# A change to a kernel

A Trainium2 kernel in raw Bass. Each change is traced through the code before it is run; then its result is given, and at the end why.

## The inputs

From the reference program:

~~~python
D_MODEL = 1024
BATCH = 1
SEQ = 256
DEPTH = 1
D_MIX = D_MODEL
D_ATT = D_MIX // 2
ATT_HEAD_DIM = 64
ATT_HEADS = D_ATT // ATT_HEAD_DIM
D_MLSTM = D_MIX - D_ATT
MLSTM_HEADS = 4
MLSTM_HEAD_DIM = D_MLSTM // MLSTM_HEADS
IN_WIDTH = 3 * D_ATT + 4 * D_MLSTM + 2 * MLSTM_HEADS
MOBA_BLOCK = 256
MOBA_TOPK = 3
MOBA_Q_CHUNK = 32
ROPE_THETA = 10000.0
MLSTM_CHUNK = 128
CONV_WIDTH = 4
N_GROUPS = 4
EXPERTS_PER_GROUP = 8
N_EXPERTS = N_GROUPS * EXPERTS_PER_GROUP
TOP_K_EXPERTS = 2
D_EXPERT = 512
MOE_BLOCK_ROWS = 256
NORM_EPS = 1e-6
NEG_INF = -1e30
DEPTH_2 = 2
N_MIXERS = 2
GRID_W = 64
Q_BLOCK = 128
EPS = 1e-6
A_HEAD_DIM = 64
A_N_HEADS = D_MODEL // (2 * A_HEAD_DIM)
A_ROT = A_HEAD_DIM // 4
ROPE_THETA_1D = 500000.0
B_HEAD_DIM = 128
B_N_HEADS = D_MODEL // B_HEAD_DIM
B_N_KV = max(1, B_N_HEADS // 4)
B_GROUP = B_N_HEADS // B_N_KV
ROPE_THETA_AXIAL = 10000.0
D_FF = -(-8 * D_MODEL // (3 * 256)) * 256
N_A_LAYERS = (DEPTH_2 + 1) // 2
N_B_LAYERS = DEPTH_2 // 2
def setup_inputs(seed=0):
    out = dict(first_inputs(seed))
    for name, value in second_inputs(seed + 1).items():
        if name != "x":
            out[name + "_2"] = value
    return out
def setup_inputs(seed=0):
    import zlib
    import numpy as np
    out = dict(_drawn_inputs(seed))
    spreads = {}
    factors = {'norm1_g': 8.0,
     'conv_b': 8.0,
     'attn_out_g': 8.0,
     'mlstm_out_g': 8.0,
     'norm2_g': 5.324,
     'b_rg': 8.0,
     'b_re': 8.0,
     'norm_f_g': 2.743,
     'ada_b_2': 3.591,
     'norm1_g_2': 8.0,
     'norm2_g_2': 7.206,
     'a_lam_k1_2': 4.352,
     'a_lam_q2_2': 64.0,
     'a_lam_k2_2': 200.0,
     'a_subln_g_2': 8.0,
     'b_qnorm_g_2': 8.0,
     'b_knorm_g_2': 8.0,
     'final_g_2': 7.179}
    for name, (base, spread) in spreads.items():
        noise = np.random.default_rng([zlib.crc32(name.encode()), seed]).standard_normal(out[name].shape)
        drawn = base * np.exp(spread * noise) if base else spread * noise
        out[name] = jnp.asarray(drawn.astype(out[name].dtype))
    for name, factor in factors.items():
        out[name] = (out[name] * factor).astype(out[name].dtype)
    return out
~~~

## The kernel

This version passes the check below. Parts that the changes do not touch are left out, as marked.

~~~python
import numpy as np
import concourse.bass as bass
from concourse import mybir
from contextlib import ExitStack
F32 = mybir.dt.float32
F32R = mybir.dt.float32r
I32 = mybir.dt.int32
U32 = mybir.dt.uint32
ALU = mybir.AluOpType
ACT = mybir.ActivationFunctionType
AX = mybir.AxisListType
D = 1024
NK = 8
EPS = 1e-6
RING = 4
NSP = 4
WB = 4096
WORK = 24448
UNIT = 4096
# ... lines 20 to 32 left out
C_MG = C_AG + 4
# ... lines 34 to 37 left out
U_ADA, U_IN, U_OUT, U_AQKV, U_AWO, U_BQKV, U_BWO, U_FIN, U_FOUT = 0, 36, 43, 45, 51, 53, 56, 58, 80
K_ID, K_ONE = 0, 128
# ... lines 40 to 42 left out
def constants():
# ... lines 44 to 68 left out
    src = np.concatenate([-np.sin(ar), np.sin(ar), -np.sin(ac), np.sin(ac)], 1)
# ... lines 70 to 76 left out
class Rec:
    def __init__(self, sem, step, marked=False):
        self.sem, self.step, self.marked, self.value = sem, step, marked, 0
class Queue:
    def __init__(self, eng, sem, gsem):
        self.eng, self.sems, self.g = eng, (sem, gsem), 0
        self.ops = []
        self.cur = self.ops
    def wait(self, recs):
# ... lines 86 to 93 left out
    def dma(self, sem, out, in_, after=()):
        self.wait(after)
        r = Rec(sem, 16, True)
        self.cur.append(("op", self.eng.dma_start, (out, in_), {}, r))
        return r
def count(ops, at):
    for o in ops:
        if o[0] == "op" and o[4].marked:
            r = o[4]
            at[r.sem.name] = at.get(r.sem.name, 0) + r.step
            r.value = at[r.sem.name]
        elif o[0] == "if":
            count(o[3], at)
def emit(q, ops, seen):
    for o in ops:
        if o[0] == "wait":
            r = o[1]
            if seen.get(r.sem.name, 0) < r.value:
                q.eng.wait_ge(r.sem, r.value)
                seen[r.sem.name] = r.value
        elif o[0] == "op":
            ins = o[1](*o[2], **o[3])
            if o[4].marked:
                ins.then_inc(o[4].sem, o[4].step)
# ... lines 118 to 122 left out
class Banks:
    def __init__(self, banks):
        self.b = banks
        self.free = [(i, []) for i in range(len(banks))]
    def take(self):
        i, recs = self.free.pop(0)
        return i, self.b[i], recs
    def give(self, i, recs):
        self.free.append((i, list(recs)))
def program(nc, t, dbg=None):
    vt, sc, te, sy, gp = nc.vector, nc.scalar, nc.tensor, nc.sync, nc.gpsimd
    ctx = ExitStack()
    with ctx:
        def sb(name, shape, dt=F32):
            return ctx.enter_context(nc.sbuf_tensor(name, shape, dt))
        def sem(name):
            return ctx.enter_context(nc.semaphore(name))
        V = Queue(vt, sem("v_done"), sem("v_guard"))
        A = Queue(sc, sem("a_done"), sem("a_guard"))
        T = Queue(te, sem("t_done"), sem("t_guard"))
        S = Queue(sy, sem("s_done"), sem("s_guard"))
# ... lines 144 to 150 stand in the diff
        cst = sb("cst", [128, KN])
        w40 = sb("w40", [128, NK, 40])
        wgt = sb("wgt", [128, NK, 8])
# ... lines 154 to 164 left out
        with nc.sbuf_tensor("mem", [128, WB + WORK], F32) as mem:
            pass
        memr = sb("memr", [128, WB + WORK], F32R)
        sp = memr[:, 0:WB].rearrange("p (z a n) -> p z a n", z=NSP, a=2)
        xT = x[:, :, :]
        PB = Banks([ctx.enter_context(nc.psum_tensor(f"ps{i}", [128, 512], F32)) for i in range(8)])
        ident = cst[:, K_ID:K_ID + 128]
# ... lines 172 to 183 left out
        def span(o, *shape):
            n = int(np.prod(shape))
            assert o + n <= WORK
            return shaped(mem[:, WB + o:WB + o + n], shape)
        def region(o, n=8):
            return shaped(memr[:, WB + o:WB + o + 256 * n], (n, 256))
        def bc(ap, shape, axis):
            return ap.unsqueeze(axis).to_broadcast(shape)
        s_ext = sem("s_ext")
        s_out = sem("s_out")
        ld_cols = S.dma(sem("s_cols"), cols[:, :], t["cols"])
        ld_c1 = S.dma(sem("s_c1"), cst[:, 0:256], t["cst1"])
        ld_x = A.dma(sem("s_x"), x[:, :, :], t["x"])
        s_ld2 = sem("s_ld2")
# ... lines 198 to 211 left out
        def mixed(*seq):
            for u, n in seq:
                packed(u, whole[:n])
        ada = lambda i, n: (U_ADA + 12 * i + n, 0)
        mixed(ada(0, 0), ada(0, 2), (U_IN + 3, 8), ada(0, 1), ada(0, 3), (U_IN + 4, 8), ada(0, 4), (U_IN + 6, 8), ada(0, 5),
              (U_IN + 5, 8), ada(0, 6), (U_IN, 8), ada(0, 7), (U_IN + 1, 8), (U_IN + 2, 8), ada(0, 8), ada(1, 0), (U_OUT, 8),
              ada(0, 9), ada(1, 1), (U_OUT + 1, 8), ada(0, 10), ada(0, 11), ada(1, 2), ada(1, 3))
        for e in range(32):
# ... lines 220 to 227 stand in the diff
            mixed(*[(U_FIN + 11 * i + n, 8) for n in range(11)],
                  *[(U_FOUT + 6 * i + n, 8 if n < 5 else 4) for n in range(6)])
# ... lines 230 to 237 stand in the diff
                return
            state["load"] += 1
            state["recs"][n] = S.dma(ringsem[slot], slots[slot][:, 0:units[n].shape[1]], units[n], after=after)
            state["slot"][n] = slot
# ... lines 242 to 245 left out
        def unit(view):
            n = next_unit(state["use"])
            state["use"] = n + 1
            s = slots[state["slot"][n]]
            v = {"cols": lambda: s.rearrange("p (k n) -> p k n", k=8),
                 "rows": lambda: s.rearrange("p (k n) -> p k n", k=4)}[view]()
# ... lines 252 to 258 stand in the diff
        sp_free = [[] for _ in range(NSP)]
        sp_rec = [None] * NSP
        side = []
        def stage():
            while not st["hold"] and st["made"] < len(slabs) and st["made"] < st["used"] + NSP:
                n, j = slabs[st["made"]]
                if n not in state["recs"]:
                    return
                z = st["made"] % NSP
                st["made"] += 1
                src = slots[state["slot"][n]][:, 512 * j:512 * j + 512]
                r = A(sc.activation, sp[:, z, 0, :], src, ACT.Copy, after=[state["recs"][n]] + sp_free[z])
                sp_rec[z] = V(vt.tensor_tensor, sp[:, z, 1, :], src, sp[:, z, 0, :], ALU.subtract, after=[r])
                if j == dense[n][-1]:
                    load_unit(state["slot"][n], [sp_rec[z]])
# ... lines 274 to 285 left out
        for slot in range(RING):
# ... lines 287 to 289 left out
        def mm(out, lhsT, rhs, start, stop, after=(), **kw):
            return T(te.matmul, out, lhsT, rhs, start=start, stop=stop, after=after, **kw)
        tables = [None]
        def use_tables(name):
            if tables[0] != name:
                tables[0] = name
                A(sc.preload_act_table_set, name)
        LOG_EXP, SILU = "natural_log_exp_and_others", "silu_and_others"
# ... lines 298 to 315 left out
        ada_rec = {}
# ... lines 317 to 319 left out
        def ada_mm(i, n):
            w, ld = unit("cols")
            src = csb[:, 0 if i == 0 else 1, :, :]
            b, ps, fr = PB.take()
            for k in range(8):
                j = k % 4
                r = mm(ps[32 * j:32 * j + 32, :], src[:, k, :], w[:, k, :], k < 4, k >= 4,
                       after=([ld, cs_r[0 if i == 0 else 1]] + fr) if k == 0 else ())
            release(r)
            ada_made.append((i, n, b, ps, r))
# ... lines 330 to 337 left out
        def ada_unit(i, n):
            if len(ada_open) == 2:
                ada_close()
            ada_mm(i, n)
            ada_copy()
# ... lines 343 to 359 left out
        def make_am(i, half, gcol, lo=0, hi=2):
# ... lines 361 to 367 left out
        def mm3(out, a, b, start, stop, after=()):
# ... lines 369 to 371 left out
        def project(x2, x_r, evac, order=tuple(range(8))):
# ... lines 373 to 411 left out
        ones = cst[:, K_ONE:K_ONE + 128]
# ... lines 413 to 420 left out
        h2_free = []
        class Norm:
# ... lines 423 to 431 left out
            def fold(self, after=()):
                src, free, r = self.todo.pop(0)
# ... lines 434 to 447 left out
        def modulate_x(i, half, rB_r, x_r, hooks={}, scale=None, plain=False, recs=None):
            held, frees = None, list(h2_free)
            recs = {} if recs is None else recs
# ... lines 451 to 486 left out
        def fold_out(a2, a_r, ks, i, half, x_r, norm=None):
# ... lines 488 to 515 left out
        def turn(src, src_r, dst, after, out, waits=0, n=4, scale=1.0):
            for _ in range(waits):
                yield
            for c2 in range(0, n, 2):
# ... lines 520 to 524 left out
                p3 = ps[:, :].rearrange("p (a b) -> p a b", a=2)
# ... lines 526 to 547 left out
        x_r = {c: ld_x for c in range(8)}
# ... lines 549 to 614 left out
        def conv_copy(u, bk, r):
            outs = []
            for m2 in range(2):
                b, ps, _ = bk[m2]
# ... lines 619 to 658 left out
        def gate_rows(rg):
            b, ps, fr = PB.take()
            for g in range(2):
                for tt in range(2):
                    r = T(te.transpose, ps[0:4, 256 * g + 128 * tt:256 * g + 128 * tt + 128], gtok[:, tt, 4 * g:4 * g + 4],
                          ident, after=fr + [rg])
            r1 = V(vt.tensor_scalar, rw[:, IG, :], ps[0:4, 0:256], bg[:, 0:1], None, ALU.add, after=[r, ld_rows])
# ... lines 666 to 706 left out
        def mlstm():
# ... lines 708 to 737 left out
            for c in range(2):
# ... lines 739 to 786 left out
                rs = [V(vt.scalar_tensor_tensor, out=kmt[:, h, :], in0=kmt[:, h, :], scalar=cols[:, C_MG + h:C_MG + h + 1],
# ... lines 788 to 799 left out
        def attention_first():
# ... lines 801 to 826 left out
            def turn_e(h):
                z, y = h % 2, h % 3
                b, ps, fr = PB.take()
                for j, a in enumerate((0, 256, 128)):
                    r = T(te.transpose, ps[:, 128 * j:128 * j + 128], eS[:, y, a:a + 128], ident, after=fr + mid[h])
                e_fr[y] = [r]
                mid[h] = A(sc.activation, eT[:, z, :], ps[:, 0:384], ACT.Copy, after=[r] + t_fr[z] + start)
                PB.give(b, [mid[h]])
            def values(h):
                ch, base, z = h // 2, 64 * (h % 2), h % 2
                if h % 2 == 0:
                    ob[ch] = PB.take()
                b, ps, fr = ob[ch]
                mm(ps[base:base + 64, 0:256], va[:, 0, 64 * h:64 * h + 64], eT[:, z, 0:256], True, False,
# ... lines 841 to 846 stand in the diff
            def finish(ch):
                b, ps, r, rq = ob[ch]
                z, u = ch % 2, ch % 3
                b2, p2, fr = PB.take()
                r2 = mm(p2[:, 0:256], cst[:, K_BD:K_BD + 128], sq[:, ch, :], True, True, after=fr + [rq])
                sq_free[ch] = [r2]
                r2 = A(sc.activation, oB[:, z, :], p2[:, 0:256], ACT.Ln, bias=EPS, scale=1.0 / 64, after=[r2] + o_fr[z] + start)
# ... lines 854 to 859 left out
                ra = A(sc.activation, c2_[0][:, ch, :], uu[:, u, :], ACT.Copy, after=[r])
                c_r[ch] = [V(vt.tensor_tensor, c2_[1][:, ch, :], uu[:, u, :], c2_[0][:, ch, :], ALU.subtract, after=[ra])]
                uu_free[u] = c_r[ch]
            for s_ in range(12):
                if s_ < 8:
# ... lines 865 to 875 left out
        for _ in conv_step:
# ... lines 877 to 909 left out
        def rope_unit(store, dst, recs, scale):
            rec = []
            def ev(tt, ps, dep):
                X = ps[:, :].rearrange("p (h a n) -> p h a n", h=8, a=2)
                d, m = store[:, tt, :], mb_[:, tt, :].rearrange("p (h a n) -> p h a n", h=8, a=2)
                V(vt.tensor_tensor, d.rearrange("p (h n) -> p h n", h=8), ps[:, :].rearrange("p (h n) -> p h n", h=8),
                  bc(cc[:, tt, :], [128, 8, 64], 1), ALU.mult, after=dep + rope_r)
                r1 = V(vt.tensor_tensor, m[:, :, 0, :], X[:, :, 1, :], bc(ssn[:, tt, 0:32], [128, 8, 32], 1), ALU.mult,
                       after=rope_fr[tt])
                r2 = V(vt.tensor_tensor, m[:, :, 1, :], X[:, :, 0, :], bc(ssn[:, tt, 32:64], [128, 8, 32], 1), ALU.mult)
                rec.append(V(vt.tensor_tensor, d, d, mb_[:, tt, :], ALU.add, after=[r1, r2]))
                rope_fr[tt] = [rec[-1]]
                return r2
            last = project(h2, h2_r, ev)[1]
            side.append(turn(store, rec, dst, [], recs, 2, 4, scale))
            return last
        rope_fr = [[], []]
        rope_unit(qst, qT, qt_r, 0.125)
        ada_unit(0, 7)
        rope_unit(kst, kT, kt_r, 1.0)
        vr, h_last = project(h2, h2_r, lambda tt, ps, dep: A(sc.activation, va[:, tt, :], ps[:, :], ACT.Copy, after=dep))
        va_r += vr
        load_unit(RING, [h_last])
# ... lines 933 to 938 stand in the diff
        side.append(paced(at_, [0] * 8))
        wo1, _ = fold_out(c2_, c_r, (4, 5, 6, 7), 0, 0, x_r)
# ... lines 941 to 968 stand in the diff
        for k in range(8):
            for tt in range(2):
                r = mm(ps[:, 40 * tt:40 * tt + 40], hT[:, k, 128 * tt:128 * tt + 128], w40[:, k, :], k == 0 and tt == 0,
                       k == 7 and tt == 1, after=fr + [h_r[k], ld_rows])
        lg_r = V(vt.tensor_tensor, lg, ps[:, 0:80].rearrange("p (t n) -> p t n", t=2),
                 bc(rows[:, R_BR:R_BR + 40], [128, 2, 40], 1), ALU.add, after=[r, ld_rows])
        PB.give(b, [lg_r])
        xr = []
        for tt in range(2):
            for c4 in range(2):
                b, ps, fr = PB.take()
                for c in range(4):
                    r = T(te.transpose, ps[:, 128 * c:128 * c + 128], hT[:, 4 * c4 + c, 128 * tt:128 * tt + 128], ident, after=fr)
                xr.append(A(sc.activation, xn[:, tt, 512 * c4:512 * c4 + 512], ps[:, :], ACT.Copy, after=[r] + free_a))
                PB.give(b, [xr[-1]])
        hT_last = r
        ada_close(True)
        ada_unit(1, 2)
# ... lines 987 to 995 left out
        for tt in range(2):
            r1 = V(vt.max, mx8[:, tt, :], lg[:, tt, 0:8], after=[lg_r])
# ... lines 998 to 1006 left out
        for tt in range(2):
            r1 = V(vt.max, ml8[:, tt, :], es8[:, tt, :], after=[r])
            rr.append(V(vt.max_index, idx[:, tt, :], ml8[:, tt, :], es8[:, tt, :], after=[r1]))
        e2d = eif.rearrange("p (t n) -> p t n", t=2)
        r = V(vt.tensor_copy, e2d, idx[:, :, 0:2], after=rr)
        eif_r = V(vt.scalar_tensor_tensor, out=e2d, in0=bc(gif, [128, 2, 2], 2), scalar=8.0, in1=e2d,
                  op0=ALU.mult, op1=ALU.add, after=[r])
        oh = cmp[:, 0:4, :].rearrange("p (t s) n -> p t s n", t=2)
        r = V(vt.tensor_tensor, cmp[:, 0:4, :], bc(iota, [128, 4, 32], 1), bc(eif, [128, 4, 32], 2), ALU.is_equal,
              after=[eif_r] + free_a)
        msk = cmp[:, 4:6, :]
        msk_r = V(vt.tensor_tensor, msk, oh[:, :, 0, :], oh[:, :, 1, :], ALU.add, after=[r])
        b, ps, fr = PB.take()
        um = cst[:, K_U:K_U + 128]
        mm(ps[:, 0:32], um, msk[:, 0, :], True, True, after=fr + [msk_r])
        mm(ps[:, 32:64], um, msk[:, 1, :], True, False)
        mm(ps[:, 32:64], ones, msk[:, 0, :], False, True)
        mm(ps[:, 64:96], ones, msk[:, 0, :], True, False)
        r = mm(ps[:, 64:96], ones, msk[:, 1, :], False, True)
        ada_unit(1, 3)
        ada_close(True)
        iop = sm(32)
# ... lines 1029 to 1057 stand in the diff
                   op0=ALU.is_gt, op1=ALU.add, after=[r2])
        PB.give(b, [r2])
        ntot = sc8[:, 18:19]
        r2 = V(vt.tensor_reduce, ntot, extra, AX.X, ALU.add, after=[r2])
        n_r = V(vt.tensor_copy, nreg[0:1, 0:1], ntot[0:1, :], after=[r2])
        xgT_free = [[], []]
# ... lines 1064 to 1071 stand in the diff
                for c in range(4):
# ... lines 1073 to 1080 stand in the diff
                    o = V(vt.tensor_copy, d, p3, after=[r] + xgT_free[z])
# ... lines 1082 to 1087 stand in the diff
            a = silu(hb[0:64, z, :], ps[0:64, 0:256], [r] + h_free[z])
            a = V(vt.tensor_tensor, hh[0:64, z, :], hb[0:64, z, :], ps[64:128, 0:256], ALU.mult, after=[a])
            PB.give(b, [a])
            b2, p2, fr = PB.take()
            for c in range(2):
                r2 = T(te.transpose, p2[:, 64 * c:64 * c + 64], hh[0:64, z, 128 * c:128 * c + 128],
                       cst[0:64, K_ID:K_ID + 64], after=fr + [a])
            h_free[z] = [r2]
            a = A(sc.activation, hTe[:, z, :, :], p2[:, 0:128].rearrange("p (c n) -> p c n", c=2), ACT.Copy,
                  after=[r2] + hTe_free[z])
            PB.give(b2, [a])
            return a
        def y_out(q, zy, ps, r):
            ev = []
            for j in range(4):
                dst = Yb[32 * q:32 * q + 32, zy, 256 * j:256 * j + 256]
                src = ps[32 * j:32 * j + 32, 0:256]
                if j % 2:
                    ev.append(A(sc.activation, dst, src, ACT.Copy, after=[r] + Y_free[zy]))
                else:
                    ev.append(V(vt.tensor_copy, dst, src, after=[r] + Y_free[zy]))
            return ev
        def scatter(g, zy, deps, first, last):
            if first:
# ... lines 1112 to 1136 stand in the diff
        ww = sc8[:, 12:16].rearrange("p (t n) -> p t n", t=2)
        r = V(vt.tensor_tensor, ge, lg[:, :, 0:4], mx8[:, :, 0:1].to_broadcast([128, 2, 4]), ALU.subtract)
        rp = V(vt.tensor_tensor, pp, ml8[:, :, 1], ml8[:, :, 0], ALU.subtract)
        use_tables(LOG_EXP)
        r = A(sc.activation, ge, ge, ACT.Exp, after=[r])
        rp = A(sc.activation, pp, pp, ACT.Exp, after=[rp])
        use_tables(SILU)
        r = V(vt.tensor_reduce, gw, ge, AX.X, ALU.add, after=[r])
        gw_r = V(vt.reciprocal, gw, gw, after=[r])
        r2 = V(vt.tensor_scalar, sc8[:, 16:18], pp, 1.0, None, ALU.add, after=[rp])
        r2 = V(vt.reciprocal, sc8[:, 16:18], sc8[:, 16:18], after=[r2])
        r2 = V(vt.tensor_tensor, ww[:, :, 0], sc8[:, 16:18], gw, ALU.mult, after=[r2, gw_r])
# ... lines 1149 to 1176 stand in the diff
                e = 4 * g + q
                w1u, l1 = unit("cols")
                w3u, l3 = unit("cols")
                b, ps, fr = PB.take()
# ... lines 1181 to 1194 stand in the diff
                    for j in range(4):
                        r = mm(ps[32 * j:32 * j + 32, 0:256], hTe[:, e % 2, kx % 2, 32 * (kx // 2):32 * (kx // 2) + 32],
                               w2u[:, kx, 256 * j:256 * j + 256], kx == 0, kx == 3, after=fr + [a, l2])
                release(r)
                hTe_free[e % 2] = [r]
# ... lines 1200 to 1208 stand in the diff
        for q in QS:
            regs[id(q)] = q.eng.alloc_register(f"nx{len(regs)}")
            q.cur.append(("load", regs[id(q)], nreg[0:1, 0:1]))
        base_free = list(PB.free)
# ... lines 1213 to 1216 left out
                nest[id(q)].append(("if", regs[id(q)], n, body))
                nest[id(q)] = body
                q.cur, q.g = body, 1
# ... lines 1220 to 1228 stand in the diff
                V.wait(moe_r)
                A.wait(moe_r)
                r = V(vt.tensor_tensor_scan, cum, ones[:, 0:32], extra, 0.0, ALU.mult, ALU.add)
# ... lines 1232 to 1238 stand in the diff
                r2 = V(vt.tensor_scalar, ebs, ebs, 32.0, None, ALU.mult, after=[r2])
                r3 = V(vt.tensor_tensor, cmp, bc(iota, [128, 16, 32], 1), bc(eid, [128, 16, 32], 2), ALU.is_equal,
                       after=[r1])
                rp = []
                for tt in range(2):
                    for src, dst in ((posm, pmx), (wt, wmx)):
                        r = V(vt.tensor_tensor, c3, cmp, bc(src[:, tt, :], [128, 16, 32], 1), ALU.mult, after=[r3, r2] + rp)
                        rp = [V(vt.tensor_reduce, dst[:, tt, :], c3, AX.X, ALU.add, after=[r])]
# ... lines 1247 to 1260 stand in the diff
                S.cur.append(("load", ereg, eidi[0:1, i:i + 1]))
                ev_ = S.eng.snap(ereg, min_val=0, max_val=31) if False else ereg
                b, ps, fr = PB.take()
                nst = 0
                for wname in ("w1", "w3"):
                    for half in range(2):
                        src = ("dyn", wname, half)
                        ld = Rec(s_ext, 16, True)
                        S.wait(hx_free)
                        S.cur.append(("op", dyn_load, (nc, t, wname, half, ereg, w8), {}, ld))
                        for k4 in range(4):
# ... lines 1272 to 1278 stand in the diff
                xgT_free[z] = [r]
                a = silu_mul(i, b, ps, r)
                b, ps, fr = PB.take()
                for half in range(2):
                    ld = Rec(s_ext, 16, True)
                    S.wait(hx_free)
                    S.cur.append(("op", dyn_load, (nc, t, "w2", half, ereg, w8), {}, ld))
                    for k2 in range(2):
                        kx = 2 * half + k2
                        for j in range(4):
                            r = mm(ps[32 * j:32 * j + 32, 0:256], hTe[:, i % 2, kx % 2, 32 * (kx // 2):32 * (kx // 2) + 32],
                                   w8[:, 1024 * k2 + 256 * j:1024 * k2 + 256 * j + 256], kx == 0, kx == 3,
                                   after=fr + [a, ld])
                    hx_free = [r]
                hTe_free[i % 2] = [r]
# ... lines 1294 to 1326 stand in the diff
        h2_r = modulate_x(1, 0, rB_r, x1_r, {3: ada_copy}, scale=am1_r)
        r = A(sc.activation, lam[:, 0:2], lam[:, 0:2], ACT.Exp, after=[lam_in])
        lam_r = V(vt.scalar_tensor_tensor, out=lam[:, 2:3], in0=lam[:, 1:2], scalar=-LAM_INIT, in1=lam[:, 0:1],
                  op0=ALU.add, op1=ALU.subtract, after=[r])
        def second_norm():
            for _ in range(4):
                yield
            b, ps, fr = PB.take()
            for n in range(8):
                r = mm(ps[:, 0:256], ones, sqX[:, n, :], n == 0, n == 7, after=fr + [sq_r[n]])
            r = A(sc.activation, rB2, ps[:, 0:256], ACT.Ln, bias=EPS, scale=1.0 / D, after=[r, nf_last])
# ... lines 1338 to 1340 left out
            for n in range(8):
                x_r[n] = V(vt.scalar_tensor_tensor, out=xT[:, n, :], in0=xT[:, n, :], scalar=cols[:, C_NF + n:C_NF + n + 1],
                           in1=rB2, op0=ALU.mult, op1=ALU.mult, after=[r, x1_r[n]])
# ... lines 1344 to 1347 left out
        x_r = {}
        stat = [sm(64), sm(64)]
        for i in (1, 2):
# ... lines 1351 to 1362 left out
            es_, nm_, nn_ = (v.rearrange("p (h c t) -> p h c t", h=8, t=2)
                            for v in (stat[0][:, 0:16 * nps], stat[0][:, 32:32 + 16 * nps], stat[1][:, 0:16 * nps]))
            e_fr = [[] for _ in range(4)]
# ... lines 1366 to 1372 stand in the diff
                for tt in range(2):
                    qs = slice(128 * tt, 128 * tt + 128)
                    for c, (b, ps, fr) in enumerate(banks):
                        if i == 1:
                            r = mm(ps[:, 256 * tt:256 * tt + 256], qT[64 * c:64 * c + 64, h, qs],
                                   kT[64 * c:64 * c + 64, h, :], True, True, after=fr + dep)
                        else:
                            r = mm(ps[:, 256 * tt:256 * tt + 256], qT[:, h, qs], kT[:, h // 4, :], True, True,
# ... lines 1381 to 1385 left out
                for tt in range(2):
                    j = 2 * h + tt
                    ex_r[j] = [A(sc.activation, e2[:, j % 4, c, :], banks[c][1][:, 256 * tt:256 * tt + 256], ACT.Exp,
# ... lines 1389 to 1416 left out
            def values(h):
                z = h % 2
                b, ps, fr = PB.take()
                for c in range(2):
                    if i == 1:
                        vv = vb[:, c, 128 * h:128 * h + 128]
                    else:
                        vv = kvb[:, c, 256 + 128 * (h // 4):256 + 128 * (h // 4) + 128]
                    r = mm(ps[:, 0:256], vv, e2T[:, z, c, :], c == 0, c == 1,
                           after=fr + [mid[2 * h], mid[2 * h + 1]] + v_r[h // 4])
                eT_fr[z] = [r]
                o_ps[h] = (b, ps, r)
                if i == 1:
                    rq = A(sc.activation, sq[:, h % 4, :], ps[:, 0:256], ACT.Square, after=[r] + sq_free[h % 4])
                    o_ps[h] += (rq,)
            def finish(h):
                b, ps, r = o_ps[h][0:3]
                if i == 1:
# ... lines 1435 to 1447 left out
                    src = uu[:, u, :]
                else:
                    src = ps[:, 0:256]
# ... lines 1451 to 1470 left out
            if i == 1:
                def qk_unit(dst, slot, scale, tag, g, after):
                    store = qst[slot]
                    rec = []
                    def ev(tt, ps, dep):
                        d = store[:, tt, :]
                        r = A(sc.activation, d, ps[:, :], ACT.Copy, scale=scale, after=dep + list(after))
                        X = d.rearrange("p (h n) -> p h n", h=8)[:, :, 0:16]
# ... lines 1479 to 1483 left out
                        r1 = V(vt.tensor_tensor, mb[:, :, 0:8], X[:, :, 8:16],
                               bc(cst[:, K_SA + 16 * tt:K_SA + 16 * tt + 8], [128, 8, 8], 1), ALU.mult)
                        r2 = V(vt.tensor_tensor, mb[:, :, 8:16], X[:, :, 0:8],
                               bc(cst[:, K_SA + 16 * tt + 8:K_SA + 16 * tt + 16], [128, 8, 8], 1), ALU.mult)
                        rec.append(V(vt.tensor_tensor, X, ma, mb, ALU.add, after=[r0, r1, r2]))
                        rope_fr[tt] = [rec[-1]]
                        return r
                    _, last = project(h2, h2_r, ev)
                    out = []
                    tag[g] = out
                    side.append(turn(store, rec, dst[:, 4 * g:4 * g + 4, :], free_a, out, 2))
                    return last
                def v_unit(g):
                    v_r[g], last = project(h2, h2_r, lambda tt, ps, dep: A(
                        sc.activation, vb[:, tt, 512 * g:512 * g + 512], ps[:, :], ACT.Copy, after=dep + free_a))
                    return last
# ... lines 1500 to 1505 stand in the diff
                v_unit(0)
                ada_unit(1, 8)
                side.append(paced(at_, [1] * 8))
                qk_unit(qT, 2, 0.125, qt_r, 1, free_a)
                ada_unit(2, 2)
                qk_unit(kT, 0, 1.0, kt_r, 1, qt_r[0])
                ada_unit(2, 3)
# ... lines 1513 to 1516 left out
                ada_unit(1, 9)
                ada_unit(1, 10)
                side.append(paced(at_, [0] * 9))
            else:
                qr2, kr2 = [[], []], []
                nr_fr = [list(free_a), list(free_a)]
                nsc = [0]
                def norm_rope(buf, nh, qk_, after, tt, out):
# ... lines 1525 to 1528 left out
                    s_, l_, r_ = (stat[1][:, 32 + 16 * (j % 2) + 4 * m:32 + 16 * (j % 2) + 4 * m + nh] for m in range(3))
# ... lines 1530 to 1534 left out
                    r1 = [V(vt.tensor_tensor, g(w4)[:, :, :, a, :], g(buf)[:, :, :, 1 - a, :],
# ... lines 1536 to 1542 left out
                    r1 = V(vt.tensor_tensor, s1, s1, w4, ALU.add, after=r1 + [r2])
                    r1 = V(vt.tensor_tensor, f(buf), f(s1), bc(r_, [128, nh, 128], 2), ALU.mult, after=[r1, rb])
# ... lines 1545 to 1568 left out
                _, h2_last = project(h2, h2_r, q_ev(1))
# ... lines 1570 to 1586 left out
            h2_free = [h2_last]
            wo1, _ = fold_out(c2_, c_r, (0, 1, 2, 3), i, 0, x_r)
# ... lines 1589 to 1594 left out
            x_r, c_last = fold_out(c2_, c_r, (4, 5, 6, 7), i, 0, wo1, nm)
# ... lines 1596 to 1604 left out
            for n in range(11):
                bk, ff_last = project_T(h2, h2_r, 128, 256)
                for m in range(2):
                    f = 2 * n + m
                    z = f % 4
                    b, ps, _ = bk[m]
# ... lines 1611 to 1617 left out
                if i == 1 and n == 1:
                    rtab = span(22936, 1024).rearrange("p (q t m n) -> p q t m n", q=2, t=2, m=2)
                    rtab_r = []
                    for qk_, (o, c) in enumerate(((R_QN, float(128 ** -0.5)), (R_KN, 1.0))):
                        gr = rows[:, o:o + 128].rearrange("p (b a n) -> p b a n", b=2, a=2)
# ... lines 1623 to 1633 left out
            h2_free = [ff_last]
            nm = Norm()
            x_r, _ = fold_out(act2, f_r, tuple(range(22)), i, 1, x_r, nm)
# ... lines 1637 to 1660 left out
        def _(e):
            emit(S, S.ops, {})
        @block.vector
        def _(e):
            emit(V, V.ops, {})
        @block.scalar
        def _(e):
            emit(A, A.ops, {})
        @block.tensor
        def _(e):
            emit(T, T.ops, {})
def dyn_load(nc, t, name, half, reg, w8):
    e = nc.sync.snap(reg, min_val=0, max_val=31)
    src = t[name][bass.ds(e, 1), :, 2048 * half:2048 * half + 2048].rearrange("a p n -> p (a n)")
# ... lines 1675 to 1735 left out
~~~

## The check

Each version is built for the chip and then run in the instruction-level simulator with its race detector on. The run must end, and the outputs must be finite and agree with the reference within bounds. A version can fail by a data race, a semaphore race, a deadlock, NaN or inf, wrong values, a read of memory that it has not written, or a refusal by the build. The simulator fills memory that was never written with NaN and refuses most reads of bytes that still belong to an earlier tile.

## Change 1, to the kernel above

~~~diff
--- before.py
+++ after.py
@@ -144,7 +144,7 @@
         G = Queue(gp, sem("g_done"), sem("g_guard"))
         QS = [V, A, T, S]
         ring = sb("ring", [128, RING, UNIT])
-        ringsem = [sem(f"ring{i}") for i in range(RING + 2)]
+        ringsem = [sem(f"ring{i}") for i in range(RING + 4)]
         x = sb("x", [128, NK, 256])
         rows = sb("rows", [128, RN])
         cols = sb("cols", [128, CN])
@@ -220,8 +220,7 @@
             for name in ("w1", "w3", "w2"):
                 units.append(t[name][e])
         moe_last = len(units)
-        mixed(ada(1, 4), ada(1, 5))
-        mixed((U_AQKV, 8), ada(1, 6), (U_AQKV + 2, 8), ada(1, 7), (U_AQKV + 4, 8), ada(1, 8), (U_AQKV + 1, 8), ada(2, 2),
+        mixed((U_AQKV, 8), ada(1, 4), ada(1, 5), ada(1, 6), (U_AQKV + 2, 8), ada(1, 7), (U_AQKV + 4, 8), ada(1, 8), (U_AQKV + 1, 8), ada(2, 2),
               (U_AQKV + 3, 8), ada(2, 3), (U_AQKV + 5, 8), ada(1, 9),
               ada(1, 10), (U_AWO, 8), ada(1, 11), (U_AWO + 1, 8), ada(2, 0), ada(2, 1))
         for i in range(2):
@@ -230,8 +229,9 @@
             if i == 0:
                 mixed(ada(2, 4), ada(2, 5), (U_BQKV + 2, 8), (U_BQKV, 8), (U_BQKV + 1, 8), ada(2, 6), ada(2, 7), ada(2, 8),
                       (U_BWO, 8), ada(2, 9), (U_BWO + 1, 8), ada(2, 10), ada(2, 11))
-        state = {"load": 0, "use": 0, "recs": {}, "slot": {}}
-        slots = [ring[:, i, :] for i in range(RING)] + [mem[:, WB:WB + UNIT], mem[:, 0:WB]]
+        state = {"load": 0, "use": 0, "recs": {}, "slot": {}, "last": {}}
+        slots = [ring[:, i, :] for i in range(RING)] + [mem[:, WB:WB + UNIT], mem[:, 0:WB]] + [
+            mem[:, WB + o:WB + o + UNIT] for o in (9240, 13336)]
         def load_unit(slot, after):
             n = state["load"]
             if n >= len(units) or (slot >= RING and n >= moe_last):
@@ -252,7 +252,9 @@
             in_use.append(n)
             return v, state["recs"][n]
         def release(rec):
-            load_unit(state["slot"][in_use.pop(0)], [rec])
+            slot = state["slot"][in_use.pop(0)]
+            state["last"][slot] = rec
+            load_unit(slot, [rec])
         in_use = []
         slabs = [(n, j) for n in sorted(dense) for j in dense[n]]
         st = {"made": 0, "used": 0, "hold": False}
@@ -841,6 +843,7 @@
                    after=fr + [mid[h]] + va_r)
                 r = mm(ps[base:base + 64, 128:256], va[:, 1, 64 * h:64 * h + 64], eT[:, z, 256:384], False, True)
                 t_fr[z] = [r]
+                at_last[:] = [r]
                 if h % 2:
                     rq = A(sc.activation, sq[:, ch, :], ps[:, 0:256], ACT.Square, after=[r] + sq_free[ch] + start)
                     ob[ch] = (b, ps, r, rq)
@@ -933,6 +936,7 @@
         ada_unit(0, 8)
         ada_unit(1, 0)
         drain()
+        at_last = []
         at_ = attention_first()
         for _ in range(3):
             next(at_)
@@ -941,28 +945,31 @@
         drain()
         for _ in at_:
             pass
+        load_unit(RING + 2, at_last)
         ada_close(True)
         ada_unit(0, 9)
         ada_unit(1, 1)
         nm = Norm()
         x_r, last = fold_out(c2_, c_r, (0, 1, 2, 3), 0, 0, wo1, nm)
         load_unit(RING + 1, [last])
+        load_unit(RING + 3, [last])
         ada_close(True)
         ada_mm(0, 10)
         rB_r = nm.close()
         ada_mm(0, 11)
         h_r = modulate_x(0, 1, rB_r, x_r, {3: ada_copy}, plain=True)
-        posm, wt, extra = span(18688, 2, 32), span(18752, 2, 32), span(18816, 32)
         xn = span(6144, 2, 1024)
-        xgT = span(8192, 2, 8, 128)
-        Sg = span(10240, 2, 1024)
-        Sw = span(4096, 2, 1024)
-        SwT = span(12288, 8, 256)
-        Yb = span(14336, 2, 1024)
-        hb, hh = span(16384, 2, 256), span(16896, 2, 256)
-        hTe = span(17408, 2, 2, 64)
-        cmp = span(17664, 16, 32)
-        NF = span(18976, 8, 128)
+        xgT = [span(8192, 8, 128), span(17432, 8, 128)]
+        Yb = span(18456, 2, 1024)
+        posm, wt, extra = span(20504, 2, 32), span(20568, 2, 32), span(20632, 32)
+        hb, hh = span(20888, 2, 256), span(21400, 2, 256)
+        hTe = span(21912, 2, 2, 64)
+        cmp = span(22168, 16, 32)
+        Sw = span(22680, 2, 128)
+        Sg = span(22936, 2, 2, 128)
+        SwT = span(23448, 2, 256)
+        Sx = span(23960, 2, 128)
+        NF = span(4096, 8, 128)
         free_a = [last]
         lg = sm(80).rearrange("p (t n) -> p t n", t=2)
         b, ps, fr = PB.take()
@@ -1029,29 +1036,22 @@
         ri = V(vt.tensor_scalar, iop, iota, 1.0, None, ALU.add)
         r1 = V(vt.scalar_tensor_tensor, out=posm, in0=ps[:, 0:64].rearrange("p (t n) -> p t n", t=2), scalar=1.0,
                in1=msk, op0=ALU.add, op1=ALU.mult, after=[r])
-        def onehot_g(pm, lo, hi, after):
-            n = hi - lo
-            return [V(vt.tensor_tensor, Sg[:, tt, 32 * lo:32 * hi].rearrange("p (e s) -> p e s", e=n),
-                      bc(iop, [128, n, 32], 1), bc(pm[:, tt, lo:hi], [128, n, 32], 2), ALU.is_equal, after=after)
+        def onehot_g(pm, g, dst, after):
+            return [V(vt.tensor_tensor, dst[:, tt, :].rearrange("p (e s) -> p e s", e=4),
+                      bc(iop, [128, 4, 32], 1), bc(pm[:, tt, 4 * g:4 * g + 4], [128, 4, 32], 2), ALU.is_equal, after=after)
                     for tt in range(2)]
-        def onehot_w(pm, wtt, gr):
-            out, n = [], pm.shape[2]
+        def onehot_w(src, wtt, g, after):
+            out = [V(vt.tensor_tensor, Sw[:, tt, :].rearrange("p (e s) -> p e s", e=4),
+                     src[:, tt, :].rearrange("p (e s) -> p e s", e=4), bc(wtt[:, tt, 4 * g:4 * g + 4], [128, 4, 32], 2),
+                     ALU.mult, after=list(after) + Sw_free) for tt in range(2)]
+            b, ps, fr = PB.take()
             for tt in range(2):
-                sg_ = Sg[:, tt, 0:32 * n].rearrange("p (e s) -> p e s", e=n)
-                sw_ = Sw[:, tt, 0:32 * n].rearrange("p (e s) -> p e s", e=n)
-                out.append(V(vt.tensor_tensor, sw_, sg_, bc(wtt[:, tt, :], [128, n, 32], 2), ALU.mult, after=gr))
-            rs = []
-            for g2 in range(0, n // 4, 2):
-                b, ps, fr = PB.take()
-                for g in range(2):
-                    for tt in range(2):
-                        r = T(te.transpose, ps[:, 256 * g + 128 * tt:256 * g + 128 * tt + 128],
-                              Sw[:, tt, 128 * (g2 + g):128 * (g2 + g) + 128], ident, after=fr + out)
-                rs.append(A(sc.activation, SwT[:, g2:g2 + 2, :], ps[:, :].rearrange("p (g n) -> p g n", g=2), ACT.Copy,
-                            after=[r] + free_a))
-                PB.give(b, [rs[-1]])
-            return out + rs
-        s_r = onehot_g(posm, 0, 4, [r1, ri] + free_a)
+                r = T(te.transpose, ps[:, 128 * tt:128 * tt + 128], Sw[:, tt, :], ident, after=fr + out)
+            Sw_free[:] = [r]
+            r = A(sc.activation, SwT[:, g % 2, :], ps[:, 0:256], ACT.Copy, after=[r] + SwT_free[g % 2])
+            PB.give(b, [r])
+            return out, r
+        s_r = onehot_g(posm, 0, Sg[:, 0, :, :], [r1, ri] + free_a)
         r2 = V(vt.tensor_scalar, extra, ps[:, 64:96], 32.5, None, ALU.is_gt)
         for n in range(2, 8):
             r2 = V(vt.scalar_tensor_tensor, out=extra, in0=ps[:, 64:96], scalar=32.0 * n + 0.5, in1=extra,
@@ -1064,8 +1064,10 @@
         Y_free = [[], []]
         h_free = [[], []]
         hTe_free = [[], []]
+        gather_r = []
+        Sw_free, SwT_free, Sg_free = [], [[], []], [[], []]
         accb = []
-        def gather(g, z, deps):
+        def gather(src, z, deps):
             outs = []
             for c4 in range(2):
                 b, ps, fr = PB.take()
@@ -1073,8 +1075,8 @@
                     kx = 4 * c4 + c
                     for tt in range(2):
                         r = mm(ps[:, 128 * c:128 * c + 128], xn[:, tt, 128 * kx:128 * kx + 128],
-                               Sg[:, tt, 128 * g:128 * g + 128], tt == 0, tt == 1, after=fr + deps + xr)
-                d, p3 = xgT[:, z, 4 * c4:4 * c4 + 4, :], ps[:, :].rearrange("p (a b) -> p a b", a=4)
+                               src[:, tt, :], tt == 0, tt == 1, after=fr + deps + xr)
+                d, p3 = xgT[z][:, 4 * c4:4 * c4 + 4, :], ps[:, :].rearrange("p (a b) -> p a b", a=4)
                 if c4:
                     o = A(sc.activation, d, p3, ACT.Copy, after=[r] + xgT_free[z])
                 else:
@@ -1082,6 +1084,7 @@
                 PB.give(b, [o])
                 outs += [o] * 4
             xgT_free[z] = []
+            gather_r[:] = [r]
             return outs
         def silu_mul(e, b, ps, r):
             z = e % 2
@@ -1112,25 +1115,25 @@
                 accb.extend(PB.take() for _ in range(4))
             for n in range(8):
                 b, ps, fr = accb[n // 2]
-                r = mm(ps[:, 256 * (n % 2):256 * (n % 2) + 256], Yb[:, zy, 128 * n:128 * n + 128], SwT[:, g, :],
+                r = mm(ps[:, 256 * (n % 2):256 * (n % 2) + 256], Yb[:, zy, 128 * n:128 * n + 128], SwT[:, g % 2, :],
                        first and n % 2 == 0, last and n % 2 == 1, after=list(deps) + (fr if first else []))
+                acc_r[n // 2] = r
             Y_free[zy] = [r]
-            return r
+            SwT_free[g % 2] = [r]
         def scatter_more(g, zy, deps):
             for n in range(0, 8, 2):
                 b, ps, fr = PB.take()
                 for m in range(2):
-                    r = mm(ps[:, 256 * m:256 * m + 256], Yb[:, zy, 128 * (n + m):128 * (n + m) + 128], SwT[:, g, :], True, True,
+                    r = mm(ps[:, 256 * m:256 * m + 256], Yb[:, zy, 128 * (n + m):128 * (n + m) + 128], SwT[:, g % 2, :], True, True,
                            after=fr + list(deps))
                 vs = [V(vt.scalar_tensor_tensor, out=xT[:, n + m, :], in0=ps[:, 256 * m:256 * m + 256],
                         scalar=mcol[:, 0, 40 + n + m:41 + n + m], in1=xT[:, n + m, :], op0=ALU.mult, op1=ALU.add,
                         after=[r, ada_rec[(0, 10 + n // 4)]] + more_r) for m in range(2)]
                 PB.give(b, vs)
             Y_free[zy] = [r]
+            SwT_free[g % 2] = [r]
             more_r[:] = vs[-1:]
-        xgr = {0: gather(0, 0, s_r)}
-        use_tables(SILU)
-        s_r += onehot_g(posm, 4, 32, [r1, ri])
+        xgr = {0: gather(Sg[:, 0, :, :], 0, s_r)}
         ge = sc8[:, 0:8].rearrange("p (t n) -> p t n", t=2)
         gw = sc8[:, 8:10]
         pp = sc8[:, 10:12]
@@ -1149,28 +1152,26 @@
         ww_r = V(vt.tensor_tensor, ww[:, :, 1], ww[:, :, 0], pp, ALU.mult, after=[r2])
         for tt in range(2):
             r = V(vt.tensor_scalar, wt[:, tt, :], oh[:, tt, 0, :], ww[:, tt, 0:1], None, ALU.mult, after=[ww_r])
-            s_r.append(V(vt.scalar_tensor_tensor, out=wt[:, tt, :], in0=oh[:, tt, 1, :], scalar=ww[:, tt, 1:2],
-                         in1=wt[:, tt, :], op0=ALU.mult, op1=ALU.add, after=[r]))
-        sw_r = onehot_w(posm, wt, s_r + [hT_last])
+            wt_r = V(vt.scalar_tensor_tensor, out=wt[:, tt, :], in0=oh[:, tt, 1, :], scalar=ww[:, tt, 1:2],
+                     in1=wt[:, tt, :], op0=ALU.mult, op1=ALU.add, after=[r])
         nfc = sm(8)
         r = V(vt.tensor_tensor, nfc, cols[:, C_NF:C_NF + 8], cols[:, C_NF:C_NF + 8], ALU.mult, after=[ld_cols])
-        r = V(vt.tensor_scalar, nfc, nfc, EPS, None, ALU.add, after=[r])
-        for n in range(8):
-            nf_r = V(vt.tensor_scalar, NF[:, n, :], ones, nfc[:, n:n + 1], None, ALU.mult, after=[r])
+        nfc_r = V(vt.tensor_scalar, nfc, nfc, EPS, None, ALU.add, after=[r])
         am1_r = make_am(1, 0, C_N1B)
         am1_r = V(vt.tensor_tensor, am[:, 1, 0, :], am[:, 1, 0, :], cols[:, C_NF:C_NF + 8], ALU.mult, after=[am1_r])
         lam = sm(4)
         subc = sm(1)
         lrow = rows[:, R_LAM:R_LAM + 256].rearrange("p (a n) -> p a n", a=4)
-        ltmp = span(18176, 64)
+        ltmp = span(22168, 64)
         sub_r = V(vt.tensor_scalar, subc, cols[:, C_SUB:C_SUB + 1], 1.0 - LAM_INIT, None, ALU.mult, after=[ld_cols])
         rl = []
         for j in range(2):
-            r = V(vt.tensor_tensor, ltmp, lrow[:, 2 * j, :], lrow[:, 2 * j + 1, :], ALU.mult, after=rl)
+            r = V(vt.tensor_tensor, ltmp, lrow[:, 2 * j, :], lrow[:, 2 * j + 1, :], ALU.mult, after=rl + [wt_r])
             rl = [V(vt.tensor_reduce, lam[:, j:j + 1], ltmp, AX.X, ALU.add, after=[r])]
         lam_in = rl[0]
-        ex_r = r2
-        for g in range(8):
+        more_r, acc_r = [], {}
+        GUARD = 3
+        def group(g):
             z = g % 2
             ys = []
             for q in range(4):
@@ -1181,14 +1182,17 @@
                 for k in range(8):
                     for j in range(4):
                         w = (w1u, w3u)[j // 2]
-                        r = mm(ps[32 * j:32 * j + 32, 0:256], xgT[:, z, k, 32 * q:32 * q + 32],
+                        r = mm(ps[32 * j:32 * j + 32, 0:256], xgT[z][:, k, 32 * q:32 * q + 32],
                                w[:, k, 256 * (j % 2):256 * (j % 2) + 256], k == 0, k == 7, after=fr + [l1, l3, xgr[g][k]])
                 release(r)
                 release(r)
                 xgT_free[z] = [r]
                 a = silu_mul(e, b, ps, r)
-                if q == 1 and g + 1 < 8:
-                    xgr[g + 1] = gather(g + 1, 1 - z, s_r if g == 0 else [])
+                if q == 1 and g + 1 < 8 and g != GUARD:
+                    next_gather(g + 1)
+                if q == 2:
+                    sw_r = onehot_w(Sg[:, z, :, :], wt, g, [wt_r])
+                    Sg_free[z] = sw_r[0]
                 w2u, l2 = unit("rows")
                 b, ps, fr = PB.take()
                 for kx in range(4):
@@ -1200,9 +1204,16 @@
                 ev = y_out(q, z, ps, r)
                 PB.give(b, ev)
                 ys += ev
-            r = scatter(g, z, ys + sw_r, g == 0, g == 7)
-        moe_r = [r]
-        more_r = []
+            scatter(g, z, ys + [sw_r[1]], g == 0, g == 7)
+        def next_gather(g):
+            z = g % 2
+            s_ = onehot_g(posm, g, Sg[:, z, :, :], [r1, ri] + Sg_free[z] + Sg_read[z])
+            xgr[g] = gather(Sg[:, z, :, :], z, s_)
+            Sg_read[z] = list(gather_r)
+        Sg_read = [list(gather_r), []]
+        for g in range(GUARD + 1):
+            group(g)
+        moe_r = [acc_r[3]]
         for q in QS:
             q.wait([n_r])
         regs = {}
@@ -1220,9 +1231,9 @@
         def unguard():
             for q in QS:
                 q.cur, q.g = q.ops, 0
-        eid, ebs = span(18848, 16), span(18864, 16)
+        eid, ebs = span(20664, 16), span(20680, 16)
         eidi = sb("eidi", [128, 16], I32)
-        pmx, wmx, cum = span(18880, 2, 16), span(18912, 2, 16), span(18944, 32)
+        pmx, wmx, cum = span(20696, 2, 16), span(20728, 2, 16), span(20760, 32)
         for gg in range(4):
             guard(4 * gg)
             if gg == 0:
@@ -1232,7 +1243,7 @@
                 r = V(vt.tensor_tensor, cmp, bc(iota[:, 0:16], [128, 16, 32], 2), bc(cum, [128, 16, 32], 1), ALU.is_ge,
                       after=[r])
                 r1 = V(vt.tensor_reduce, eid, cmp, AX.X, ALU.add, after=[r])
-                c3 = span(18176, 16, 32)
+                c3 = span(23448, 16, 32)
                 r2 = V(vt.tensor_tensor, c3, cmp, bc(extra, [128, 16, 32], 1), ALU.mult, after=[r])
                 r2 = V(vt.tensor_reduce, ebs, c3, AX.X, ALU.add, after=[r2])
                 r2 = V(vt.tensor_tensor, ebs, iop[:, 0:16], ebs, ALU.subtract, after=[r2])
@@ -1247,14 +1258,17 @@
                 r = V(vt.tensor_tensor, pmx, pmx, bc(ebs, [128, 2, 16], 1), ALU.subtract, after=rp)
                 rq = V(vt.tensor_scalar, eid, eid, 31.0, None, ALU.min, after=[r3])
                 eidi_r = V(vt.tensor_copy, eidi[:, :], eid, after=[rq])
-                sx_g = onehot_g(pmx, 0, 16, [r] + moe_r)
-                sx_r = sx_g + onehot_w(pmx, wmx, sx_g)
+                pm_r = r
                 S.wait([eidi_r])
                 ereg = sy.alloc_register("ereg")
                 w8 = hT[:, :, :].rearrange("p a b -> p (a b)")
-                hx_free = [hT_last] + moe_r + sx_r
+                hx_free = [hT_last] + moe_r
+                sx_free = []
             z = gg % 2
-            gr = gather(gg, z, sx_r)
+            sx_r = onehot_g(pmx, gg, Sx, [pm_r] + sx_free + moe_r)
+            gr = gather(Sx, z, sx_r)
+            sw_x = onehot_w(Sx, wmx, gg, [pm_r])
+            sx_free = list(gather_r) + sw_x[0]
             ys = []
             for q in range(4):
                 i = 4 * gg + q
@@ -1272,7 +1286,7 @@
                             k = 4 * half + k4
                             for j in range(2):
                                 jj = j + (0 if wname == "w1" else 2)
-                                r = mm(ps[32 * jj:32 * jj + 32, 0:256], xgT[:, z, k, 32 * q:32 * q + 32],
+                                r = mm(ps[32 * jj:32 * jj + 32, 0:256], xgT[z][:, k, 32 * q:32 * q + 32],
                                        w8[:, 512 * k4 + 256 * j:512 * k4 + 256 * j + 256], k == 0, k == 7,
                                        after=fr + [ld] + gr)
                         hx_free = [r]
@@ -1294,33 +1308,40 @@
                 ev = y_out(q, z, ps, r)
                 PB.give(b, ev)
                 ys += ev
-            scatter_more(gg, z, ys + sx_r)
+            scatter_more(gg, z, ys + [sw_x[1]])
             unguard()
-        b, ps, fr = base_free.pop(0)[0], None, None
-        PB.free = base_free
-        use_tables(LOG_EXP)
         join_v = V(vt.tensor_copy, sc8[:, 20:21], sc8[:, 18:19])
         join_a = A(sc.activation, sc8[:, 21:22], sc8[:, 18:19], ACT.Copy)
-        join_t = mm(PB.b[b][:, 0:32], ident, ident[:, 0:32], True, True, after=[join_v, join_a])
-        PB.free = [(i, r_ + [join_v, join_a]) for i, r_ in PB.free] + [(b, [])]
-        sp_free = [[join_t] for _ in range(NSP)]
-        h2_free = [join_t, join_a]
+        jb, fr = base_free.pop(0)
+        join_t = mm(PB.b[jb][:, 0:32], ident, ident[:, 0:32], True, True, after=fr + [join_v, join_a])
+        PB.free = [(i, r_ + [join_v, join_a]) for i, r_ in base_free] + [(jb, [])]
+        joined = [join_v, join_a, join_t]
+        for fr in xgT_free + Y_free + h_free + hTe_free + SwT_free + [Sw_free]:
+            fr[:] = joined
+        for n in range(8):
+            nf_r = V(vt.tensor_scalar, NF[:, n, :], ones, nfc[:, n:n + 1], None, ALU.mult, after=[nfc_r] + joined)
+        next_gather(GUARD + 1)
+        for g in range(GUARD + 1, 8):
+            group(g)
+        use_tables(LOG_EXP)
+        moe_r = [acc_r[3]]
+        sp_free = [[state["last"][RING + 1]] for _ in range(NSP)]
+        h2_free = [state["last"][RING]]
         sqX = span(8192, 8, 256)
         rB2 = span(18976, 256)
         x1_r, x_r2, sq_r = {}, {}, {}
-        ada_mm(1, 4)
         b, ps, fr = PB.take()
         for n in range(8):
             a_ = accb[n // 2]
             x1_r[n] = V(vt.scalar_tensor_tensor, out=xT[:, n, :], in0=a_[1][:, 256 * (n % 2):256 * (n % 2) + 256],
                         scalar=mcol[:, 0, 40 + n:41 + n], in1=xT[:, n, :], op0=ALU.mult, op1=ALU.add,
-                        after=[join_t, ada_rec[(0, 10 + n // 4)]])
+                        after=[acc_r[3], ada_rec[(0, 10 + n // 4)]])
             if n % 2:
                 PB.give(a_[0], [x1_r[n]])
-            sq_r[n] = A(sc.activation, sqX[:, n, :], xT[:, n, :], ACT.Square, after=[x1_r[n], join_t])
+            sq_r[n] = A(sc.activation, sqX[:, n, :], xT[:, n, :], ACT.Square, after=[x1_r[n]] + moe_r)
             r = mm(ps[:, 0:256], NF[:, n, :], sqX[:, n, :], n == 0, n == 7, after=fr + [sq_r[n], nf_r])
         nf_last = r
-        ada_mm(1, 5)
+        ada_mm(1, 4)
         r = A(sc.activation, rB, ps[:, 0:256], ACT.Ln, bias=EPS * EPS, scale=1.0 / D, after=[r])
         PB.give(b, [r])
         rB_r = A(sc.activation, rB, rB, ACT.Exp, scale=-0.5, after=[r])
@@ -1366,7 +1387,7 @@
             eT_fr = [[], []]
             oB_fr = [[], []]
             ex_r, mid, o_ps, c_r, rcp = {}, {}, {}, {}, {}
-            free_a = list(x_r.values()) if i == 2 else [join_v, join_a, join_t]
+            free_a = list(x_r.values()) if i == 2 else list(moe_r)
             def scores(h):
                 banks = [PB.take() for _ in range(nps)]
                 dep = qt_r[h // 4] + kt_r[h // 4]
@@ -1500,6 +1521,7 @@
                 rope_fr = [[nf_last], [nf_last]]
                 side.append(second_norm())
                 qk_unit(qT, 0, 0.125, qt_r, 0, free_a)
+                ada_unit(1, 5)
                 ada_unit(1, 6)
                 qk_unit(kT, 1, 1.0, kt_r, 0, free_a)
                 ada_unit(1, 7)
~~~

### Trace

1. Hunks in order.
- `ringsem` grows from 6 to 8.
- `ada(1, 4)` and `ada(1, 5)` move behind `(U_AQKV, 8)`.
- Slots 6 and 7 appear at work offsets 9240 and 13336. `release` records `state["last"]`.
- `at_last` captures the last values matmul. Two extra `load_unit` calls follow.
- The MoE spans are laid out anew. `Sg` becomes two group buffers, `Sw` one, `SwT` two, `Sx` is new, and `NF` moves to 4096.
- `onehot_g`, `onehot_w`, `gather` and `scatter` work per group.
- The expert loop becomes `group(g)`, with groups 0 to 3 before the guarded extras and 4 to 7 after.
- `eid`, `pmx` and `c3` move.
- The join now resets the free lists. `moe_r`, `h2_free`, `sp_free` and `free_a` rest on T records.

2. Space, in fp32 elements. Slot 4 is 0..4096, NF 4096..5120, xn 6144..8192, xgT[0] 8192..9216. Slot 6 is 9240..13336, slot 7 13336..17432, xgT[1] 17432..18456. Yb ends at 20504, posm 20568, wt 20632, extra 20664, eid 20680, ebs 20696, pmx 20728, wmx 20760, cum 20792. Then hb 20888..21400, hh to 21912, hTe to 22168, cmp to 22680, Sw to 22936, Sg to 23448, SwT to 23960 and Sx to 24216. WORK is 24448, so 232 elements (928 bytes per partition) remain. `ltmp` and `c3` overlap others deliberately.

3. `ltmp` covers cmp rows 0 and 1, which hold `oh`. Its write carries `rl + [wt_r]`, and `wt_r` is the last reader of `oh`. Closed.

4. Does `c3` at 23448 destroy a live SwT? The V queue waits `moe_r = [acc_r[3]]`, set by group 3's last scatter matmul, so earlier SwT reads are done. The guarded SwT copy on A follows transposes, which follow Sw products waiting on `pm_r`, which follows the last c3 reduction. Ordered.

5. Early loads. Slot 6 is filled after `at_last`, the last `values` matmul. Slot 7 is filled after the last fold. Whether `finish` or `c2_` uses 9240..13336 is decided by left-out lines, so nothing printed shows a conflict. At the far end, `slot >= RING and n >= moe_last` stops further loads. `sqX` (8192..10240) overlaps slot 6, but its write waits on `moe_r`, which follows every MoE matmul; matmuls complete in program order.

6. First trips of `group`. At g=0, q=1, `next_gather(1)` writes Sg[:,1], whose lists are empty. At q=2 `onehot_w` reads Sg[:,0] with `[wt_r]`, later on V than `s_r`. At g=1, q=2, Sg[:,1] is read with the old `wt_r`: stale? V's `silu_mul` product of g=1, q=0 waits for A, which waits for matmuls on `xgr[1]`, which wait for the gather and its one-hots. That chain closes it. At q=1 of g=1 Sg[:,0] is rewritten after `Sg_free[0] + Sg_read[0]`, the V reads and the gather.

7. SwT: group 2 rewrites half 0 after `SwT_free[0]`, group 0's scatter. Sw waits on `Sw_free`, the transposes. At guard gg=0, Sx is written, and the gather's V copy waits on T, which waited on `sx_r`; the Sw product behind it is ordered. At gg=1 Sx waits on `sx_free`.

8. PSUM banks. `accb` holds four from group 0 to the end, leaving four. A group needs at most one or two at once. Guarded work uses other banks. `join_t` writes `jb` after `fr + [join_v, join_a]`, so guarded readers of that bank are finished. Accumulation in `accb` keeps its bits, because each start flag clears only its own 2 KiB bank, as "PSUM — Partial Sum Buffer" says.

9. Free lists after the guard. `for fr in xgT_free + Y_free + ...: fr[:] = joined` mutates the inner lists, so guarded records vanish from them. `Sg_free` and `Sg_read` hold only main records. `more_r` is unused afterwards.

10. Does any guarded record survive elsewhere? `next_gather` is a closure with `[r1, ri] + ...` and reads `r1` when called. Groups 1 to 3 find the posm record. Inside `guard(0)` the program scope executes `r1 = V(vt.tensor_reduce, eid, cmp, ...)`. Calls for groups 4 to 7 therefore pass a record on `v_guard`. Since `emit` writes a `wait_ge` for a value not yet seen, V may wait outside the branch for an increment that exists only inside it.

11. Two cases. If `ntot > 0`, the outer branch is taken, V has already issued that reduction, the wait is met, and posm is long complete. If `ntot == 0`, nothing printed increments `v_guard`, and V would stop before group 4's one-hots. T then waits for the gather and the run hangs. The emission of the branch (lines 118 to 122) is left out, so a compensating path cannot be seen.

12. Which case do these inputs give? `extra` is nonzero when an expert receives at least 33 of the 512 assignments, against a mean of 16. Independent balanced tokens would seldom reach it. Here the router input follows an attention and an mLSTM whose output gains are multiplied by 8, and causal running sums make tokens resemble each other, while `b_rg` and `b_re` are also scaled. Skew above 32 looks more likely than not, but the page does not settle it.

13. Tail. `x1_r` reads xT after `acc_r[3]`, whose chain includes `join_v`, after all guarded V writes. NF is written after `joined` and read with `nf_r`. Layer 1 writes over NF's area come after projections that depend on `rB_r`, hence on the NF matmuls. `sp_free` and `h2_free` name the last readers of slots 5 and 4. The activation table stays SILU until group 7 ends.

14. `ada(1, 4)` sits one unit behind the dense AQKV unit, within four ring slots. `ada_unit(1, 5)` precedes `(1, 6)`, matching the new order.

15. Weighing: the only printed fault is the rebound `r1`, which hangs only when no expert overflows. Unseen lifetimes under slot 6 add some risk. The riskiest new access is SwT reused through `c3`, closed by `V.wait(moe_r)` and `pm_r`. The forecast is a narrow pass, with a hang as the leading alternative.

Verdict before the run: it passes the check (chance of passing: 57 in 100).

### Result

The version deadlocked.

~~~text
DeadlockException: Deadlock detected!
simulate(): machine quiescent with 17 timeline(s) still parked — deadlock:
  core 0 I-1101: parked on SemWait { wait: SyncWait { sync_type: semaphore, id: 104, ant_name: Some("t_done"), wait_mode: sem_ge_imm, wait_value: Some(244), wait_reg: None }, receive_overhead_ns: 0 }
  core 0 I-15745: parked on SemWait { wait: SyncWait { sync_type: semaphore, id: 96, ant_name: Some("barrier_Pool_Activation_PE_DVE_SP_gather"), wait_mode: sem_ge_imm, wait_value: Some(4), wait_reg: None }, receive_overhead_ns: 8 }
  core 0 I-2338: parked on SemWait { wait: SyncWait { sync_type: semaphore, id: 101, ant_name: Some("v_guard"), wait_mode: sem_ge_imm, wait_value: Some(3), wait_reg: None }, receive_overhead_ns: 7 }
[cut]
~~~

## Trying a fix

Steps 10 and 11 found it. `v_guard` with wait_value 3 matches the rebound `r1`, the third V operation printed inside `guard(0)`. The `t_done` 244 wait is another parked instruction, and the message is cut. `next_gather` needs the posm records kept under a name of their own.

~~~diff
--- before.py
+++ after.py
@@ -1052,5 +1052,6 @@
             PB.give(b, [r])
             return out, r
-        s_r = onehot_g(posm, 0, Sg[:, 0, :, :], [r1, ri] + free_a)
+        posm_r = [r1, ri]
+        s_r = onehot_g(posm, 0, Sg[:, 0, :, :], posm_r + free_a)
         r2 = V(vt.tensor_scalar, extra, ps[:, 64:96], 32.5, None, ALU.is_gt)
         for n in range(2, 8):
@@ -1208,5 +1209,5 @@
         def next_gather(g):
             z = g % 2
-            s_ = onehot_g(posm, g, Sg[:, z, :, :], [r1, ri] + Sg_free[z] + Sg_read[z])
+            s_ = onehot_g(posm, g, Sg[:, z, :, :], posm_r + Sg_free[z] + Sg_read[z])
             xgr[g] = gather(Sg[:, z, :, :], z, s_)
             Sg_read[z] = list(gather_r)
~~~

The list `posm_r` is built once and no printed line binds it again, so groups 4 to 7 wait only on unguarded `v_done` values. The patch adds no instruction and no space. What remains is the code after the stopping point: groups 4 to 7, the reset free lists, and the layer 1 writes resting on `state["last"]` and `moe_r`. Those orders look closed in the printed lines, but left-out lifetimes could still hide a race. Chance of passing: 75 in 100.

The patched version passed the check.

The run confirms that the separate name ends the deadlock; the patched version was not run on a chip. The patch cures the fault, adds no order and gives up nothing of the change. The forecast's "wait only on unguarded `v_done` values" is too wide: `Sg_read[z]` holds a tensor record on `t_done`, and the matmuls also wait for ring loads. No other printed closure called after the guard shows the same slip.

## Why change 1 failed

The deciding rule comes from the code: a record whose increment stands only inside a conditional may not be awaited where the path that skips the body also arrives, unless that path brings the semaphore to the same count by other means. Lines 118 to 122, which emit the branch, are left out, but V parked on `v_guard` shows that nothing did so here. A closure reads such a name when it is called, not where it is defined.

In the first kernel the rebinding was there too, but every printed posm one-hot using `[r1, ri]` was built before the guard. A chip would be harmed: the hang guide names unsatisfiable semaphore waits as a cause of hangs.

The trace in hindsight. Steps 10 and 11 found the fault and the case `ntot == 0`. Step 12 then guessed at the data: "Skew above 32 looks more likely than not". The gains and causal sums it cites give no count of tokens per expert. Its own mean, 512 / 32 = 16 against a threshold of 32.5, pointed to the skipped branch, and the run agrees.

Step 15 therefore ranked an unproved escape above a wait whose increments all lie in `guard(0)`. The code made the extras conditional on `ntot`, so the skipped path had to work in any case. Step 10 also left the value uncounted; the three vector calls from `cum` to `eid` give 3.

The patched version does not have this fault, and it passed with the unseen lifetimes under slot 6 as they were.

To carry over. When work is moved behind a conditional block, list every name its closures read at call time and check that the block does not rebind it to a record incremented only inside; follow the path that skips the block before estimating whether the data takes it.
